# A change to a kernel

A Trainium2 kernel in raw Bass. Each change is traced through the code before it is run; then its result is given, and at the end why.

## The inputs

From the reference program:

~~~python
D_MODEL = 1024
BATCH = 1
SEQ = 512
DEPTH = 1
ATTN_HEADS = 8
HEAD_DIM = 64
ATTN_WIDTH = ATTN_HEADS * HEAD_DIM
CONV_WIDTH = D_MODEL - ATTN_WIDTH
CONV_KERNEL = 31
D_FF = 2816
FFN_KERNEL = 3
BLOCK_Q = 128
IN_WIDTH = 3 * ATTN_WIDTH + 2 * CONV_WIDTH
EPS = 1e-6
MIX_WIDTH = D_MODEL
HG_HEADS = 4
HG_DK = 128
HG_DV = 128
HG_KEY_WIDTH = HG_HEADS * HG_DK
HG_VAL_WIDTH = HG_HEADS * HG_DV
HG_CHUNK = 64
ATT_HEADS = 8
ATT_KV_HEADS = 2
ATT_GROUP = ATT_HEADS // ATT_KV_HEADS
ATT_HD = 64
ATT_Q_WIDTH = ATT_HEADS * ATT_HD
ATT_KV_WIDTH = ATT_KV_HEADS * ATT_HD
WINDOW = 128
ATT_BLOCK = 128
HG_COLS = 2 * HG_KEY_WIDTH + 2 * HG_VAL_WIDTH
ATT_COLS = ATT_Q_WIDTH + 2 * ATT_KV_WIDTH
IN_COLS = HG_COLS + ATT_COLS
CONV_W = 3
_drawn_inputs = setup_inputs
def setup_inputs(seed=0):
    out = dict(first_inputs(seed))
    for name, value in second_inputs(seed + 1).items():
        if name != "x":
            out[name + "_2"] = value
    return out
def setup_inputs(seed=0):
    import zlib
    import numpy as np
    out = dict(_drawn_inputs(seed))
    spreads = {}
    factors = {'norm1_g': 3.983,
     'q_norm_g': 8.0,
     'k_norm_g': 8.0,
     'conv_dw_b': 4.268,
     'conv_ln_g': 5.813,
     'conv_ln_b': 8.0,
     'norm2_g': 4.181,
     'ffn_dw_b': 8.0,
     'norm_mix_w_2': 3.323,
     'b_attn_2': 47.008,
     'hg_norm_w_2': 18.988,
     'sinks_2': 64.0,
     'norm_ffn_w_2': 12.406,
     'conv_b_2': 17.893,
     'final_norm_w_2': 22.957}
    for name, (base, spread) in spreads.items():
        noise = np.random.default_rng([zlib.crc32(name.encode()), seed]).standard_normal(out[name].shape)
        drawn = base * np.exp(spread * noise) if base else spread * noise
        out[name] = __import__('jax').numpy.asarray(drawn.astype(out[name].dtype))
    for name, factor in factors.items():
        out[name] = (out[name] * factor).astype(out[name].dtype)
    return out
~~~

## The kernel

This version passes the check below. Parts that the changes do not touch are left out, as marked.

~~~python
from contextlib import ExitStack
import concourse.bass as bass
from concourse import mybir
ALU = mybir.AluOpType
ACT = mybir.ActivationFunctionType
F32 = mybir.dt.float32
F32R = mybir.dt.float32r
I32 = mybir.dt.int32
AX = mybir.AxisListType
P = 128
SEQ = 512
TT = SEQ // P
DM = 1024
KD = DM // P
DFF = 2816
KF = DFF // P
# ... lines 17 to 22 left out
U_IN, U_OUT, U_UP, U_DOWN = 0, 20, 28, 72
TURN_BANK = (6, 7, 4, 5)
U_IN2, U_OUT2, U_UP2, U_DOWN2, U_END = 94, 116, 124, 168, 190
C_N1, C_N2, C_NM, C_NF = 0, 8, 16, 24
# ... lines 27 to 53 left out
):
    with ExitStack() as ctx:
        def sb(name, shape, dt=F32, stack=ctx):
            return stack.enter_context(nc.sbuf_tensor(name, shape, dt))
        def sem(name):
            return ctx.enter_context(nc.semaphore(name))
        xT = sb("xT", [P, KD, SEQ])
        h_hi = sb("h_hi", [P, KD, SEQ], F32R)
        h_lo = sb("h_lo", [P, KD, SEQ], F32R)
        w_raw = sb("w_raw", [P, 2, 2 * DM])
        w_hi = sb("w_hi", [P, 4, DM], F32R)
        w_lo = sb("w_lo", [P, 4, DM], F32R)
        ident = sb("ident", [P, P])
        ones = sb("ones", [P, P])
        par = sb("par", [P, 4, P])
        small = sb("small", [P, 64])
        stat, rstd, ss0, mhalf = (small[:, 4 * n:4 * n + 4] for n in range(4))
# ... lines 71 to 73 left out
        diag = sb("diag", [P, TT, P])
        htmp = sb("htmp", [P, 2, SEQ])
        rbs = sb("rbs", [P, SEQ])
        with ExitStack() as early:
            glu = sb("glu", [P, CT, PAD + SEQ + 2], stack=early)
            cy = sb("cy", [P, CT, SEQ], stack=early)
            qk = sb("qk", [P, 9, SEQ], stack=early)
            vtok = sb("vtok", [P, TT, SEQ], stack=early)
            sel = sb("sel", [P, 4, 32], stack=early)
            selT = sb("selT", [P, P], stack=early)
            nvar = sb("nvar", [P, 3, SEQ], stack=early)
            lnone = sb("lnone", [P, 32], stack=early)
            l32 = sb("l32", [P, P], stack=early)
            nmask = sb("nmask", [P, P], stack=early)
            nmask2 = sb("nmask2", [P, 2, P], F32R, stack=early)
            identr = sb("identr", [P, P], F32R, stack=early)
            ntri_f = sb("ntri_f", [P, P], stack=early)
            ntri = sb("ntri", [P, P], F32R, stack=early)
# ... lines 92 to 99 stand in the diff
        with ExitStack() as mid:
            m_hi = sb("m_hi", [P, 4, SEQ], F32R, stack=mid)
            m_lo = sb("m_lo", [P, 4, SEQ], F32R, stack=mid)
            kT = sb("kT", [P, 2, SEQ], stack=mid)
            vT = sb("vT", [P, SEQ], stack=mid)
            vt2 = sb("vt2", [P, TT, P], stack=mid)
            aq = sb("aq", [P, 4, SEQ], stack=mid)
            kk = sb("kk", [P, 4, SEQ], stack=mid)
            qq = sb("qq", [P, 4, SEQ], stack=mid)
            bb = sb("bb", [P, 4, SEQ], stack=mid)
            vh = sb("vh", [P, TT, SEQ], stack=mid)
# ... lines 111 to 114 left out
            with ExitStack() as sliding:
# ... lines 116 to 119 left out
            acc = sb("acc", [P, 2, TT, P], stack=mid)
# ... lines 121 to 124 left out
        with ExitStack() as late:
# ... lines 126 to 132 left out
        ps = ctx.enter_context(nc.psum_tensor("ps", [P, 8, SEQ], F32))
        s_raw = [sem(f"s_raw{n}") for n in range(2)]
        s_hi = sem("s_hi")
        s_lo = sem("s_lo")
        s_used = sem("s_used")
        s_const = sem("s_const")
        s_cdve = sem("s_cdve")
        s_prow = sem("s_prow")
        s_xin = [sem(f"s_xin{t}") for t in range(TT)]
        s_g1 = sem("s_g1")
        s_g1p = sem("s_g1p")
        s_xr = sem("s_xr")
# ... lines 145 to 154 stand in the diff
        s_sq = sem("s_sq")
        s_acc = sem("s_acc")
        s_stat = sem("s_stat")
        s_var = sem("s_var")
        s_rstd = sem("s_rstd")
        s_diag = sem("s_diag")
        s_rb = sem("s_rb")
        s_rbs = sem("s_rbs")
        s_scaled = sem("s_scaled")
        s_ht = sem("s_ht")
        s_hhi = sem("s_hhi")
        s_hlo = sem("s_hlo")
# ... lines 167 to 261 left out
        def tok(t, half):
            return xT[:, 4 * half:4 * half + 4, t * P:(t + 1) * P]
        def chunks(t):
            return t.rearrange("p (c n) -> p c n", n=P)
        def sqk(n):
            return (sq if n < 2 else htmp)[:, n % 2, :]
        def zslot(h):
            if h in (4, 5):
                return qk[:, 4:9, :].rearrange("p a n -> p (a n)")[:, (h - 4) * ZW:(h - 3) * ZW]
# ... lines 271 to 274 left out
        def unit_raw(u, down):
            pair = w_raw[:, (u // 2) % 2, :]
            if down:
                return pair.rearrange("p (c n) -> p c n", c=2)[:, u % 2, :]
            return pair.rearrange("p (k c n) -> p k c n", k=KD, c=2)[:, :, u % 2, :]
        def unit_view(t, u, down):
            w = t[:, u % 4, :]
            return w if down else w.rearrange("p (k n) -> p k n", k=KD)
# ... lines 283 to 286 left out
        def _(sp):
            def pair(p, src, at=None, first=False):
                slot = p % 2 if at is None else at
                if not first:
                    sp.wait_ge(s_lo, 2 * p - 2)
                sp.dma_start(w_raw[:, slot, :].rearrange("p (k n) -> p k n", n=src.shape[-1]),
                             src).then_inc(s_raw[slot], 16)
            def cols(w, c0):
                return w[0].rearrange("(k p) n -> p k n", p=P)[:, :, bass.ds(c0, 2 * P)]
            def rows(w, k0):
                return w[0].rearrange("(k p) n -> p k n", p=P)[:, bass.ds(k0, 2), :]
            for t in range(TT):
                sp.dma_start(xtok[:, t, :], x[0, t * P:(t + 1) * P, :]).then_inc(s_xin[t], 16)
            sp.dma_start(prow[C_N1:C_N1 + KD, 0, :], norm1_g.rearrange("l (c p) -> (l c) p", p=P)).then_inc(s_g1, 16)
# ... lines 301 to 306 stand in the diff
                          (C_CB, conv_dw_b), (C_LG, conv_ln_g), (C_LB, conv_ln_b), (C_LL, lb_logits_2),
                          (C_HG, hg_norm_w_2), (C_FB, ffn_dw_b), (C_FB2, conv_b_2), (C_BA, b_attn_2)):
                row(0, r0, a.rearrange("l (c p) -> (l c) p", p=P))
            for r0, a in ((C_QG, q_norm_g), (C_KG, k_norm_g)):
                row(0, r0, a, 0)
# ... lines 312 to 318 stand in the diff
            for n in range(4):
                pair(U_OUT // 2 + n, cols(w_out, 256 * n))
            def up(gate, val, v0, u0):
                with sp.Fori(0, NUP) as i:
                    pair(u0 // 2 + 2 * i, cols(gate, 256 * i), at=(u0 // 2) % 2)
                    pair(u0 // 2 + 1 + 2 * i, cols(val, v0 + 256 * i), at=(u0 // 2 + 1) % 2)
            def down(w, u0):
                pair(u0 // 2, rows(w, 0))
                with sp.Fori(0, 5) as i:
                    pair(u0 // 2 + 1 + 2 * i, rows(w, 4 * i + 2), at=(u0 // 2 + 1) % 2)
                    pair(u0 // 2 + 2 + 2 * i, rows(w, 4 * i + 4), at=(u0 // 2) % 2)
            up(w_up, w_up, DFF, U_UP)
            down(w_down, U_DOWN)
            for n, c0 in enumerate((2560, 2048, 2304, 512, 768, 0, 256, 1024, 1280, 1536, 1792)):
                pair(U_IN2 // 2 + n, cols(w_in_2, c0))
            for n in range(4):
                pair(U_OUT2 // 2 + n, cols(w_out_2, 256 * n))
            up(w_gate_2, w_up_2, 0, U_UP2)
            sp.dma_start(gfin, final_norm_w_2.rearrange("(l n) -> l n", l=1).to_broadcast([P, DM])).then_inc(s_gf, 16)
            down(w_down_2, U_DOWN2)
            for t in range(TT):
                for half in range(2):
                    if half == 0:
                        sp.wait_ge(s_fin, t + 1)
                    elif t < TT - 1:
# ... lines 344 to 350 left out
        def _(pool):
            pool.memset(ident[:], 0.0).then_inc(s_const, 1)
            pool.memset(ones[:], 1.0).then_inc(s_const, 1)
            pool.memset(mhalf[:], -0.5).then_inc(s_const, 1)
            pool.wait_ge(s_const, 3)
            pool.affine_select(out=ident[:], in_=ident[:], compare_op=ALU.not_equal, fill=1.0, base=0,
                               pattern=[[-1, P]], channel_multiplier=1).then_inc(s_const, 1)
            pool.memset(sel[:], 1.0).then_inc(s_const, 1)
# ... lines 359 to 373 left out
            for t in range(TT):
                pool.wait_ge(s_v0, t + 1)
                pool.tensor_tensor(rstd[:, t:t + 1], stat[:, t:t + 1], mhalf[:, t:t + 1], ALU.pow).then_inc(s_r0, 1)
            def rest(at, i=0):
                pool.wait_ge(s_hi, at + 4 * i + 1)
                down = is_down(at)
                pool.tensor_tensor(unit_view(w_lo, at, down), unit_raw(at, down),
                                   unit_view(w_hi, at, down).bitcast(F32), ALU.subtract).then_inc(s_lo, 1)
# ... lines 382 to 389 left out
            def inverse_root(n):
                pool.wait_ge(s_var, n)
                pool.tensor_tensor(rstd[:], stat[:], mhalf[:], ALU.pow).then_inc(s_rstd, 1)
            pool.wait_ge(s_lo, 2)
# ... lines 394 to 398 left out
            def add_squares(n, m):
# ... lines 400 to 402 left out
                pool.tensor_tensor(htmp[:, 0, :], htmp[:, 0, :], sq[:, m % 2, :], ALU.add).then_inc(s_acc, 1)
# ... lines 404 to 419 left out
            pool.wait_ge(s_used, U_IN2)
# ... lines 421 to 460 left out
            for t in range(TT):
                pool.wait_ge(s_var, 9 + t)
                pool.tensor_tensor(rstd[:, t:t + 1], stat[:, t:t + 1], mhalf[:, t:t + 1], ALU.pow).then_inc(s_rstd, 1)
                if t < TT - 1:
# ... lines 465 to 467 left out
        def _(act):
            def table(n):
                act.add_instruction(mybir.InstLoadActFuncSet(name=nc.get_next_instruction_name(),
                                                             act_func_set_id=n, ins=[], outs=[]))
            def lead(at, i=0):
                act.wait_ge(s_raw[(at // 2) % 2], 16 * (at // 4 + 1) + 16 * i)
                if at >= 4:
                    act.wait_ge(s_used, at + 4 * i - 3)
                down = is_down(at)
# ... lines 477 to 497 stand in the diff
                    act.activation(h_hi[:, k, :], htmp[:, k % 2, :], ACT.Copy).then_inc(s_hhi, 1)
            def gain_hi(n, gcol, u_out, ks):
                for k in ks:
                    act.wait_ge(s_x, 8 * (n - 1) + k + 1)
                    if k:
                        act.wait_ge(s_used, u_out)
                    act.activation(h_hi[:, k, :] if k else f_first[:, 0, :], xT[:, k, :], ACT.Copy,
                                   scale=par[:, 0, gcol + k:gcol + k + 1]).then_inc(s_hhi, 1)
# ... lines 506 to 512 stand in the diff
                        act.activation(glu[:, 2 * i + c - 2, PAD:PAD + SEQ], ps[:, c, :], ACT.Copy).then_inc(s_take, 1)
                    lead(u + 4)
            def take_qk(u, bank):
                act.wait_ge(s_used, u + 1)
                act.activation(qk[:, QK_TILE[u], :], ps[:, bank, :], ACT.Copy).then_inc(s_take, 1)
            def square_qk(u, n):
                act.wait_ge(s_take, n)
                act.activation(sqk(u % 4), qk[:, QK_TILE[u], :], ACT.Square).then_inc(s_qsq, 1)
            def scale_root(g):
# ... lines 522 to 524 left out
                act.activation(nvar[:, 1, :], nvar[:, 1, :], ACT.Exp, scale=-0.5).then_inc(s_qr, 1)
            def value(t):
                if t < TT - 1:
                    act.wait_ge(s_vt, t + 1)
                else:
                    act.wait_ge(s_used, 20)
                act.activation(vtok[:, t, :], ps[:, VALUE_BANK[t], :], ACT.Copy).then_inc(s_vc, 1)
            def front(h):
# ... lines 533 to 538 left out
                act.activation(z, z, ACT.Exp, scale=-1.0).then_inc(s_ab, 1)
# ... lines 540 to 544 left out
            def attended_hi(p):
                act.wait_ge(s_pv, p + 1)
                act.activation(h_hi[:, p, :], ps[:, 7, :], ACT.Copy).then_inc(s_mhi, 1)
            for u in range(8, 12):
                take_qk(u, u % 4)
                if u < 11:
                    lead(u + 4)
                square_qk(u, u + 1)
            lead(15)
# ... lines 554 to 593 left out
            for c in range(CT):
                act.wait_ge(s_lc, c + 1)
                act.activation(sqk(c), cy[:, c, :], ACT.Square).then_inc(s_lsq, 1)
# ... lines 597 to 599 left out
            act.activation(nvar[:, 2, :], ps[:, 6, :], ACT.Copy).then_inc(s_lpc, 1)
            weights(7)
            for c in range(CT):
                act.wait_ge(s_ly, c + 1)
                act.activation(cy[:, c, :], cy[:, c, :], ACT.Silu, scale=par[:, 0, C_LG + c:C_LG + c + 1],
                               bias=par[:, 0, C_LB + c:C_LB + c + 1]).then_inc(s_ls, 1)
            attended_hi(3)
            for c in range(CT):
                act.wait_ge(s_ls, c + 1)
                act.activation(h_hi[:, CT + c, :], cy[:, c, :], ACT.Copy).then_inc(s_chi, 1)
            def squares(n, m):
# ... lines 611 to 615 left out
                act.activation(sq[:, m % 2, :] if m else htmp[:, 0, :], xT[:, m, :], ACT.Square).then_inc(s_sq, 1)
# ... lines 617 to 626 left out
            def turned(c):
                for n in {1: (0, 1), 2: (2, 3), 4: (4, 5, 6, 7)}.get(c, ()):
                    act.wait_ge(s_tk, n + 1)
                    act.wait_ge(s_hlo, KD * 4)
                    act.activation(tok(n % 4, n // 4), chunks(ps[:, TURN_BANK[n % 4], :]), ACT.Copy).then_inc(s_tc, 1)
            def ffn(lay, u0, wcol, bcol):
                def quad(i, leads, wait=True, turn=lambda c: None):
                    j0 = KF * lay + 2 * i
                    def tap0(c):
                        act.activation(cv[:, c, :], ps[:, c, :], ACT.Identity,
                                       scale=par[:, 1 + lay, bass.ds(2 * KF + 2 * i + c, 1)],
                                       bias=par[:, 0, bass.ds(bcol + 2 * i + c, 1)]).then_inc(s_t0, 1)
# ... lines 639 to 641 left out
                    def hi(c):
                        act.wait_ge(s_gv, j0 + c + 1)
                        act.activation(a_hi[:, bass.ds(2 * i + c, 1), :].rearrange("p a n -> p (a n)"),
                                       cv[:, c, :], ACT.Copy).then_inc(s_ahi, 1)
                    for c in range(4):
                        act.wait_ge(s_used, u0 + 4 * i + c + 1)
# ... lines 648 to 662 left out
                else:
                    quad(0, lambda c: lead(u0 + 4 + c), wait=False)
# ... lines 665 to 667 left out
            def down(n, u0, more):
                with act.Fori(0, 4) as i:
                    for c in range(4):
                        act.wait_ge(s_used, u0 + 4 * i + c + 1)
# ... lines 672 to 675 left out
                if more:
                    for m in range(KD):
                        squares(n, m)
                        act.activation(u_hi[:, m, :], xT[:, m, :], ACT.Copy,
                                       scale=par[:, 0, C_NM + m:C_NM + m + 1]).then_inc(s_uhi, 1)
# ... lines 681 to 687 left out
            def take(n, out_ap, in_ap, func=ACT.Copy, **kw):
                act.wait_ge(s_used, U_IN2 + n + 1)
# ... lines 690 to 710 left out
            act.activation(vt2[:].rearrange("p t n -> p (t n)"), ps[:, 6, :], ACT.Copy).then_inc(s_vt2, 1)
            def o_hi(n):
                b, g = n // 2, n % 2
                act.wait_ge(s_po, n + 1)
                act.activation(m_hi[:, 2 * g:2 * g + 2, b * P:(b + 1) * P],
                               ps[:, 6, 0:2 * P].rearrange("p (j q) -> p j q", j=2), ACT.Copy).then_inc(s_ohi, 1)
            def exponentials(n):
# ... lines 718 to 720 left out
                for a in range(4):
                    act.activation(p[:, a, lo:], p[:, a, lo:], ACT.Exp, bias=w[:, 1, a:a + 1],
                                   accum_out=w[:, 3, a:a + 1]).then_inc(s_pe, 1)
# ... lines 724 to 726 left out
            for n in range(8):
# ... lines 728 to 739 left out
                for half in range(1 if n < 2 else 0, 2):
# ... lines 741 to 743 left out
                    act.activation(pT[:, n % 2, half, :], ps[:, 6 + half, :], ACT.Copy).then_inc(s_pT, 1)
# ... lines 745 to 760 left out
            def after(i):
                j, lv = i // 8, i % 8
                if lv == 2:
# ... lines 764 to 766 left out
                    act.activation(htmp[:, j % 2, :], ps[:, 6, :], ACT.Copy).then_inc(s_oc, 1)
                    act.wait_ge(s_oc, 2 * j + 1)
                    act.activation(sq[:, j % 2, :], htmp[:, j % 2, :], ACT.Square).then_inc(s_oc, 1)
            def copy_between(j):
# ... lines 771 to 773 left out
                act.activation(off[:, j % 2, 0:4, :].rearrange("p c n -> p (c n)"), ps[:, 6, :], ACT.Copy).then_inc(s_ofc, 1)
                act.activation(off[:, j % 2, 4:6, :].rearrange("p c n -> p (c n)"), ps[:, 7, 0:2 * P], ACT.Copy).then_inc(s_ofc, 1)
            for i in range(32):
# ... lines 777 to 786 left out
                if i in FILL:
                    t = FILL.index(i)
                    if t < 3:
                        act.wait_ge(s_vh, t + 1)
                        act.activation(vh[:, t, :], ps[:, t, :], ACT.Copy).then_inc(s_take2, 1)
                    elif t == 3:
                        act.wait_ge(s_used, U_IN2 + 18)
                        act.activation(vh[:, t, :], ps[:, t, :], ACT.Copy).then_inc(s_take2, 1)
                    else:
                        take(14 + t, aq[:, t - 4, :], ps[:, t - 4, :])
                if i in UNIT_LEAD:
                    lead(UNIT_LEAD[i])
# ... lines 799 to 803 left out
            for j in range(4):
                act.wait_ge(s_g2, j + 1)
                act.activation(h_hi[:, j, :], kk[:, j, :], ACT.Copy).then_inc(s_g2hi, 1)
# ... lines 807 to 809 left out
            def token_squares(t, half):
# ... lines 811 to 813 left out
                act.activation(chunks(cv[:, half, :]), tok(t, half), ACT.Square, scale=1.0 / 32.0,
                               accum_out=ssf[:, 2 * t + half:2 * t + half + 1]).then_inc(s_ssf, 1)
            def token_scaled(t):
                act.wait_ge(s_rstd, 9 + t)
                act.activation(chunks(obuf[:, 2 * t + 1, :]), tok(t, 1), ACT.Copy, scale=rstd[:, t:t + 1]).then_inc(s_rs, 1)
            for t in range(TT):
# ... lines 820 to 825 left out
            act.activation(obuf[:, 7, :], obuf[:, 7, :], ACT.Copy, scale=rstd[:, 3:4]).then_inc(s_fin3, 1)
        @block.vector
        def _(dve):
            counts = {}
            def link(ins, s, base=0):
                counts[s] = counts.get(s, base) + 1
                ins.then_inc(s, 1)
                dve.wait_ge(s, counts[s])
            def raw(n):
                t, half = n // 2, n % 2
                dve.wait_ge(s_xr, n + 1)
                dve.tensor_copy(xT[:, 4 * half:4 * half + 4, t * P:(t + 1) * P], chunks(ps[:, n % 4, :])).then_inc(s_xT, 1)
# ... lines 838 to 846 stand in the diff
            raw(2)
            raw(3)
# ... lines 849 to 872 stand in the diff
            dve.tensor_copy(identr[:], ident[:]).then_inc(s_cdve, 1)
            dve.tensor_copy(nmask2[:], nmask[:, None, :].to_broadcast([P, 2, P])).then_inc(s_cdve, 1)
# ... lines 875 to 885 stand in the diff
                                  rstd[:, :, None].to_broadcast([P, TT, P]), ALU.mult).then_inc(s_diag, 1)
            def variance(src, div):
                dve.tensor_scalar(stat[:], src, 1.0 / div, EPS, ALU.mult, ALU.add).then_inc(s_var, 1)
            def normalize(n, rb_n, gcol, bank):
                def rest(k):
                    dve.wait_ge(s_hhi, KD * n + k + 1)
                    dve.tensor_tensor(h_lo[:, k, :], htmp[:, k % 2, :], h_hi[:, k, :].bitcast(F32),
                                      ALU.subtract).then_inc(s_hlo, 1)
                dve.wait_ge(s_rb, rb_n)
                for k in range(KD):
                    if k >= 2:
                        dve.wait_ge(s_hlo, KD * n + k - 1)
                    dve.scalar_tensor_tensor(htmp[:, k % 2, :], xT[:, k, :], par[:, 0, gcol + k:gcol + k + 1],
                                             ps[:, bank, :], ALU.mult, ALU.mult).then_inc(s_ht, 1)
                    if k >= 1:
                        rest(k - 1)
                rest(KD - 1)
            def gain_lo(n, gcol, ks):
                for k in ks:
                    hi, lo = (h_hi[:, k, :], h_lo[:, k, :]) if k else (f_first[:, 0, :], f_first[:, 1, :])
                    dve.wait_ge(s_hhi, KD * n + k + 1)
                    dve.scalar_tensor_tensor(lo, xT[:, k, :], par[:, 0, gcol + k:gcol + k + 1],
                                             hi.bitcast(F32), ALU.mult, ALU.subtract).then_inc(s_hlo, 1)
# ... lines 909 to 915 left out
            def tap(i, n, c):
                j = 2 * i + c
                total = ps[:, 6 + c, :] if i == 0 else cy[:, j, :]
                if n == 0:
                    dve.tensor_scalar(total, glu[:, j, 0:SEQ], par[:, 3, j:j + 1],
                                      par[:, 0, C_CB + j:C_CB + j + 1], ALU.mult, ALU.add).then_inc(s_tap, 1)
                    return
                dve.wait_ge(s_tap, 2 * CK * i + 2 * n + c - 1)
                dve.scalar_tensor_tensor(cy[:, j, :] if n == PAD else total, glu[:, j, n:n + SEQ],
                                         par[:, 3, 4 * n + j:4 * n + j + 1], total,
# ... lines 926 to 945 left out
            def head(h):
# ... lines 947 to 952 left out
                dve.tensor_tensor(sp_lo[:, h % 2, :], z, sp_hi[:, h % 2, :].bitcast(F32),
                                  ALU.subtract).then_inc(s_spl, 1)
            def attended_lo(p):
                dve.wait_ge(s_mhi, p + 1)
                dve.tensor_tensor(h_lo[:, p, :], ps[:, 7, :], h_hi[:, p, :].bitcast(F32),
                                  ALU.subtract).then_inc(s_mlo, 1)
# ... lines 959 to 966 left out
            dve.wait_ge(s_cdve, 5)
# ... lines 968 to 972 left out
            dve.wait_ge(s_lo, 18)
# ... lines 974 to 997 left out
            for c in range(CT):
                dve.tensor_tensor(cy[:, c, :], cy[:, c, :], ps[:, 6, :], ALU.subtract).then_inc(s_lc, 1)
# ... lines 1000 to 1009 left out
            for c in range(CT):
                dve.wait_ge(s_chi, c + 1)
                dve.tensor_tensor(h_lo[:, CT + c, :], cy[:, c, :], h_hi[:, CT + c, :].bitcast(F32),
                                  ALU.subtract).then_inc(s_clo, 1)
            def residual(m, bank, sem, value):
                dve.wait_ge(sem, value)
                dve.tensor_tensor(xT[:, m, :], xT[:, m, :], ps[:, bank, :], ALU.add).then_inc(s_x, 1)
# ... lines 1017 to 1022 left out
            def norm_later(n, rb_n, gcol, lay):
# ... lines 1024 to 1030 left out
                dve.tensor_copy(rbs[:], ps[:, 5, :]).then_inc(s_rbs, 1)
# ... lines 1032 to 1037 left out
            def ffn(lay):
                def quad(i):
                    j0 = KF * lay + 2 * i
                    def scaled(c):
                        dve.wait_ge(s_used, (U_UP2 if lay else U_UP) + 4 * i + c + 1)
                        dve.tensor_tensor(ps[:, c, :], ps[:, c, :], rbs[:], ALU.mult).then_inc(s_scaled, 1)
# ... lines 1044 to 1059 left out
                    for c in range(2):
                        dve.wait_ge(s_ahi, j0 + c + 1)
                        dve.tensor_tensor(a_lo[:, bass.ds(2 * i + c, 1), :].rearrange("p a n -> p (a n)"),
                                          cv[:, c, :],
                                          a_hi[:, bass.ds(2 * i + c, 1), :].rearrange("p a n -> p (a n)").bitcast(F32),
                                          ALU.subtract).then_inc(s_alo, 1)
# ... lines 1066 to 1068 left out
            def raw_lo(k):
                dve.wait_ge(s_uhi, k + 1)
                dve.scalar_tensor_tensor(u_lo[:, k, :], xT[:, k, :], par[:, 0, C_NM + k:C_NM + k + 1],
                                         u_hi[:, k, :].bitcast(F32), ALU.mult, ALU.subtract).then_inc(s_ulo, 1)
# ... lines 1073 to 1089 left out
            dve.tensor_copy(rbs[:], ps[:, 5, :]).then_inc(s_kv, 1)
            dve.wait_ge(s_kv, 1)
            for n in range(2):
                dve.wait_ge(s_used, U_IN2 + n + 1)
                dve.tensor_tensor(ps[:, n, :], ps[:, n, :], rbs[:], ALU.mult).then_inc(s_kv, 1)
            l0, l1 = (par[:, 0, C_LL + 4 * r:C_LL + 4 * r + 4] for r in range(2))
            dve.wait_ge(s_par, 2)
# ... lines 1097 to 1099 left out
            def o_lo(n):
                b, g = n // 2, n % 2
                dve.wait_ge(s_ohi, n + 1)
                dve.tensor_tensor(m_lo[:, 2 * g:2 * g + 2, b * P:(b + 1) * P],
                                  ps[:, 6, 0:2 * P].rearrange("p (j q) -> p j q", j=2),
                                  m_hi[:, 2 * g:2 * g + 2, b * P:(b + 1) * P].bitcast(F32),
                                  ALU.subtract).then_inc(s_olo, 1)
# ... lines 1107 to 1142 left out
            for n in range(8):
# ... lines 1144 to 1148 left out
                dve.tensor_tensor(p[:, :, lo:], p[:, :, lo:],
                                  w[:, 5, :, None].to_broadcast([P, 4, 2 * P - lo]), ALU.mult).then_inc(s_p, 1)
# ... lines 1151 to 1161 left out
            def exponents(i):
# ... lines 1163 to 1168 left out
                dve.tensor_tensor(e[:, :, 1, :], b[:, :, 1, :], middle, ALU.subtract).then_inc(s_dif, 1)
# ... lines 1170 to 1174 left out
            def collect(i):
# ... lines 1176 to 1185 left out
                if lv == 0:
                    dve.tensor_tensor(d, src, ident[:, None, :].to_broadcast([P, TT, P]), ALU.mult).then_inc(s_cp, 1)
                else:
                    dve.copy_predicated(d, lmask[:, lv - 1:lv, :].to_broadcast([P, TT, P]), src).then_inc(s_cp, 1)
            def decays(j):
# ... lines 1191 to 1193 left out
                dve.tensor_tensor(kd[:, j % 2], b[:, 0:3, P - 1:P].to_broadcast([P, 3, P]), b[:, 0:3, :],
                                  ALU.subtract).then_inc(s_of, 1)
# ... lines 1196 to 1245 left out
            def gated_lo(j):
                dve.wait_ge(s_g2hi, j + 1)
                dve.tensor_tensor(h_lo[:, j, :], kk[:, j, :], h_hi[:, j, :].bitcast(F32),
                                  ALU.subtract).then_inc(s_g2lo, 1)
# ... lines 1250 to 1264 left out
            def summed(t, half):
# ... lines 1266 to 1268 left out
                else:
                    dve.wait_ge(s_used, U_END)
# ... lines 1271 to 1305 left out
            dve.tensor_scalar(obuf[:, 6, :], obuf[:, 6, :], rstd[:, 3:4], None, ALU.mult).then_inc(s_fin, 1)
        @block.tensor
        def _(pe):
            def unit_mms(bank, at, k, first, last, used=False, own=False, raw=False):
                whi, wlo = (unit_view(w, at, False)[:, k, :] for w in (w_hi, w_lo))
                hi, lo = (u_hi[:, k, :], u_lo[:, k, :]) if raw else (h_hi[:, k, :], h_lo[:, k, :])
                if own and k == 0:
                    hi, lo = f_first[:, 0, :], f_first[:, 1, :]
                pe.matmul(ps[:, bank, :], whi, hi, start=first, stop=False, skip_group_check=True)
                pe.matmul(ps[:, bank, :], whi, lo, start=False, stop=False, skip_group_check=True)
                mm = pe.matmul(ps[:, bank, :], wlo, hi, start=False, stop=last, skip_group_check=True)
                if used:
                    mm.then_inc(s_used, 1)
            def unit(at, bank, i=0, own=False):
                pe.wait_ge(s_lo, at + 4 * i + 1)
                for k in range(KD):
                    unit_mms(bank, at, k, k == 0, k == KD - 1, used=(k == KD - 1), own=own)
            def pair_first(at, n, banks, before=None, raw=False, own=False):
                pe.wait_ge(s_lo, at + 2)
                for k in range(KD):
# ... lines 1326 to 1329 left out
                    else:
                        pe.wait_ge(s_hlo, KD * n + k + 1)
                    for c in range(2):
                        unit_mms(banks[c], at + c, k, k == 0, k == KD - 1, used=(k == KD - 1), own=own, raw=raw)
            pe.wait_ge(s_const, 4)
            for n in range(2 * TT):
                t, half = n // 2, n % 2
                if half == 0:
                    pe.wait_ge(s_xin[t], 16)
                if n >= 4:
                    pe.wait_ge(s_xT, n - 3)
                for f in range(4):
                    m = 4 * half + f
                    mm = pe.transpose(ps[:, n % 4, f * P:(f + 1) * P], xtok[:, t, m * P:(m + 1) * P], ident[:])
                mm.then_inc(s_xr, 1)
# ... lines 1345 to 1384 stand in the diff
            def values(t, done, ks=range(KD), bank=None):
                bank = t if bank is None else bank
                for k in ks:
                    for n, (a, w) in enumerate(((h_hi, w_hi), (h_lo, w_hi), (h_hi, w_lo))):
                        rhs = w[:, :, k * P:(k + 1) * P]
                        mm = pe.matmul(ps[:, bank, :].rearrange("p (s n) -> p s n", n=P), a[:, k, t * P:(t + 1) * P], rhs,
                                       start=(k == 0 and n == 0), stop=(k == KD - 1 and n == 2), skip_group_check=True)
                if ks[-1] == KD - 1:
                    mm.then_inc(done, 1) if t < TT - 1 else mm.then_inc(s_used, 4)
            def statistics(g, bank):
                pe.wait_ge(s_qsq, 4 * g + 4)
                for n in range(4):
                    mm = pe.matmul(ps[32 * n:32 * n + 32, bank, :], sel[:, n, :], sqk(n), start=True, stop=True,
                                   skip_group_check=True)
                mm.then_inc(s_qst, 1)
            def spread_scale(n):
# ... lines 1401 to 1406 left out
                pe.matmul(ps[:, SCALE_BANK[n], :], selT[row:row + 32, :], nvar[row:row + 32, 1, :],
                          start=True, stop=True, skip_group_check=True).then_inc(s_qb, 1)
            def scores(heads):
# ... lines 1410 to 1412 left out
                for b in range(4):
                    for h in heads:
                        j, lo = h // 2, 64 * (h % 2)
                        pe.matmul(zps(h)[:, ZOFF[b]:ZOFF[b] + ZLEN[b]], qk[lo:lo + 64, K_TILE[j], b * P:(b + 1) * P],
                                  qk[lo:lo + 64, Q_TILE[j], b * P:SEQ], start=(b != 3), stop=False, skip_group_check=True)
                for h in heads:
                    for at, n in ((0, 1), (ZOFF[3], 2), (ZOFF[2], 1)):
                        mm = pe.matmul(zps(h)[:, at:at + n * P], identr[:], nmask2[:, 0:n, :].rearrange("p a n -> p (a n)"),
                                       start=False, stop=False, skip_group_check=True)
# ... lines 1422 to 1432 left out
            def outputs(p):
# ... lines 1434 to 1436 left out
                for b in range(4):
                    for h in (2 * p, 2 * p + 1):
                        lo = 64 * (h % 2)
                        mm = pe.matmul(ps[lo:lo + 64, 7, b * P:SEQ], vtok[:, b, h * 64:(h + 1) * 64],
                                       zslot(h)[:, ZOFF[b]:ZOFF[b] + ZLEN[b]], start=(b == 0), stop=(b == 3),
                                       skip_group_check=True)
# ... lines 1443 to 1448 left out
            def part(u, bank, ks):
                pe.wait_ge(s_lo, U_IN + u + 1)
                for k in ks:
                    unit_mms(bank, U_IN + u, k, k == 0, k == KD - 1, used=(k == KD - 1))
            def mix(m, ks, first, last):
                pe.wait_ge(s_lo, U_OUT + m + 1)
                for k in ks:
                    unit_mms(OUT_BANK[m], U_OUT + m, k, first and k == ks[0], last and k == ks[-1],
                             used=(last and k == ks[-1]))
            def value_rows(t, ks=range(KD)):
                if ks[0] == 0:
                    pe.wait_ge(s_lo, 20)
# ... lines 1461 to 1467 left out
            def channel_sums(weight, src, sem):
                for c in range(CT):
                    mm = pe.matmul(ps[32 * c:32 * c + 32, 6, :], weight, src(c), start=True, stop=True,
                                   skip_group_check=True)
# ... lines 1472 to 1477 left out
            pe.wait_ge(s_cdve, 6)
# ... lines 1479 to 1515 left out
            pe.matmul(ps[:, 6, :], l32[:], nvar[:, 0, :], start=True, stop=True, skip_group_check=True).then_inc(s_mean, 1)
# ... lines 1517 to 1564 left out
            def ffn(lay, u0, n, rb_n):
# ... lines 1566 to 1570 left out
                pe.wait_ge(s_lo, u0 + 3)
# ... lines 1572 to 1589 left out
            def down(lay, u0):
                def product(at, k, m, first=False):
                    whi, wlo = (unit_view(w, at, True) for w in (w_hi, w_lo))
                    if lay:
                        hi, lo = a_hi[:, k, :], a_lo[:, k, :]
                        t, cols = m // 2, slice(SEQ * (m % 2), SEQ * (m % 2 + 1))
                        for a, w, st in ((hi, whi, first), (lo, whi, False), (hi, wlo, False)):
                            mm = pe.matmul(ps[:, (m + 4) % 8, :], a[:, t * P:(t + 1) * P], w[:, cols], start=st, stop=False,
                                           skip_group_check=True)
                        return mm
                    hi, lo = (a[:, bass.ds(k, 1), :].rearrange("p a n -> p (a n)") for a in (a_hi, a_lo))
                    for w, a, st in ((whi, hi, first), (whi, lo, False), (wlo, hi, False)):
                        mm = pe.matmul(ps[:, (m + 4) % 8, :], w[:, m * P:(m + 1) * P], a, start=st, stop=False,
                                       skip_group_check=True)
                    return mm
                def ktile(at, k, i=0, first=False):
                    pe.wait_ge(s_lo, at + 4 * i + 1)
# ... lines 1607 to 1613 left out
                    mm.then_inc(s_used, 1)
# ... lines 1615 to 1626 left out
                pe.wait_ge(s_lo, u0 + KF)
                pe.wait_ge(s_alo, KF * (lay + 1))
                for m in range(KD):
                    for k in (KF - 2, KF - 1):
                        mm = product(u0 + k, k, m)
                        if m == KD - 1:
                            mm.then_inc(s_used, 1)
# ... lines 1634 to 1676 left out
            def sliding_outputs(n):
                b, g = n // 2, n % 2
                pe.wait_ge(s_pT, n + 1 if n < 2 else 2 * n)
                first = 1 if n < 2 else 0
# ... lines 1681 to 1690 left out
            for n in range(8):
# ... lines 1692 to 1694 left out
                pe.wait_ge(s_lo, U_IN2 + 6 + n + 1)
# ... lines 1696 to 1752 left out
            def unit2(m, ks, first, last):
                for k in ks:
                    t_hi, t_lo, at = (h_hi, h_lo, k) if k < 4 else (m_hi, m_lo, k - 4)
                    whi, wlo = (unit_view(w, U_OUT2 + m, False)[:, k, :] for w in (w_hi, w_lo))
# ... lines 1757 to 1759 left out
                if last:
                    mm.then_inc(s_used, 1)
            def attention_part(m):
                pe.wait_ge(s_take2, 19 + m)
                pe.wait_ge(s_lo, U_OUT2 + m + 1)
                unit2(m, (4, 5, 6, 7), True, False)
            def fill(i):
# ... lines 1767 to 1774 left out
                if t < 4:
                    if i == 0:
                        pe.wait_ge(s_lo, U_IN2 + 18)
                    pe.wait_ge(s_take2, 10 + t + 1)
                    values(t, s_vh, ks)
                else:
                    at = U_IN2 + 14 + t
                    pe.wait_ge(s_lo, at + 1)
# ... lines 1783 to 1839 left out
~~~

## The check

Each version is built for the chip and then run in the instruction-level simulator with its race detector on. The run must end, and the outputs must be finite and agree with the reference within bounds. A version can fail by a data race, a semaphore race, a deadlock, NaN or inf, wrong values, a read of memory that it has not written, or a refusal by the build. The simulator fills memory that was never written with NaN and refuses most reads of bytes that still belong to an earlier tile.

## Change 1, to the kernel above

~~~diff
--- before.py
+++ after.py
@@ -92,8 +92,10 @@
             nones = sb("nones", [P, P], F32R, stack=early)
             with ExitStack() as start:
                 xtok = sb("xtok", [P, TT, DM], stack=start)
-                xs = sb("xs", [P, TT, DM], stack=start)
+                r_hi = sb("r_hi", [P, KD, SEQ], F32R, stack=start)
                 prow = sb("prow", [P, 4, P], stack=start)
+            with ExitStack() as reuse:
+                r_lo = sb("r_lo", [P, KD, SEQ], F32R, stack=reuse)
             zl = sb("zl", [P, 4, ZW], stack=early)
             sp_hi = sb("sp_hi", [P, 2, ZW], F32R, stack=early)
             sp_lo = sb("sp_lo", [P, 2, ZW], F32R, stack=early)
@@ -145,10 +147,15 @@
         s_xTa = sem("s_xTa")
         s_v0 = sem("s_v0")
         s_r0 = sem("s_r0")
-        s_xs = sem("s_xs")
+        s_dg0 = sem("s_dg0")
+        s_rb0 = sem("s_rb0")
+        s_rbs0 = sem("s_rbs0")
+        s_rhi = sem("s_rhi")
+        s_rlo = sem("s_rlo")
+        s_ht0 = sem("s_ht0")
+        s_rw = sem("s_rw")
         s_pp = sem("s_pp")
         s_par = sem("s_par")
-        s_xp = sem("s_xp")
         s_xT = sem("s_xT")
         s_ss0 = sem("s_ss0")
         s_x = sem("s_x")
@@ -301,6 +308,7 @@
             A0, B0, V0 = 1536, 2048, 1024
             in_cols = [B0, A0, B0 + 256, A0 + 256, 0, 512, 256, 768, V0, V0 + 256]
             pair(0, cols(w_in, in_cols[0]), first=True)
+            pair(1, cols(w_in, in_cols[1]), first=True)
             def row(t, r0, src, c0=0):
                 sp.dma_start(prow[r0:r0 + src.shape[0], t, c0:c0 + src.shape[1]], src).then_inc(s_prow, 16)
             for r0, a in ((C_N2, norm2_g), (C_NM, norm_mix_w_2), (C_NF, norm_ffn_w_2),
@@ -312,7 +320,6 @@
                 row(0, r0, a, 64)
             for t, a in ((1, ffn_dw_w), (2, conv_w_2), (3, conv_dw_w)):
                 row(t, 0, a.rearrange("l k (c p) -> (l k c) p", p=P))
-            pair(1, cols(w_in, in_cols[1]), first=True)
             sp.dma_start(sinkb[:], sinks_2.to_broadcast([P, 8])).then_inc(s_sink, 16)
             for n in range(2, len(in_cols)):
                 pair(n, cols(w_in, in_cols[n]))
@@ -477,21 +484,29 @@
                 act.activation(unit_view(w_hi, at, down), unit_raw(at, down), ACT.Copy).then_inc(s_hi, 1)
             for t in range(TT):
                 act.wait_ge(s_xin[t], 16)
-                act.activation(xs[:, t, :], xtok[:, t, :], ACT.Square, accum_out=ss0[:, t:t + 1]).then_inc(s_ss0, 1)
-            lead(0)
+                act.activation(qk[:, 2 * t:2 * t + 2, :].rearrange("p a n -> p (a n)"), xtok[:, t, :],
+                               ACT.Square, accum_out=ss0[:, t:t + 1]).then_inc(s_ss0, 1)
             for half in range(2):
                 act.wait_ge(s_xr, 2 * TT - 1 + half)
                 act.activation(xT[:, 4 * half:4 * half + 4, (TT - 1) * P:], chunks(ps[:, 2 + half, :]),
                                ACT.Copy).then_inc(s_xTa, 1)
             act.wait_ge(s_par, 1)
+            act.wait_ge(s_xT, 6)
+            act.wait_ge(s_xTa, 2)
             for k in range(KD):
                 if k == 1:
+                    lead(0)
+                if k == 2:
                     lead(1)
-                act.wait_ge(s_xp, k + 1)
-                act.activation(h_hi[:, k, :], ps[:, 4 + k % 4, :], ACT.Copy,
-                               scale=par[:, 0, C_N1 + k:C_N1 + k + 1]).then_inc(s_hhi, 1)
+                act.activation(r_hi[:, k, :], xT[:, k, :], ACT.Copy,
+                               scale=par[:, 0, C_N1 + k:C_N1 + k + 1]).then_inc(s_rhi, 1)
+            act.wait_ge(s_rb0, 1)
+            act.activation(rbs[:], ps[:, 5, :], ACT.Copy).then_inc(s_rbs0, 1)
             lead(2)
             lead(3)
+            for k in range(KD):
+                act.wait_ge(s_ht0, k + 1)
+                act.activation(h_hi[:, k, :], htmp[:, k % 2, :], ACT.Copy).then_inc(s_hhi, 1)
             def norm_hi(n):
                 for k in range(KD):
                     act.wait_ge(s_ht, k + 1)
@@ -506,7 +521,10 @@
             for i in range(2):
                 for c in range(4):
                     u = 4 * i + c
-                    act.wait_ge(s_used, u + 1)
+                    if u < 2:
+                        act.wait_ge(s_rw, u + 1)
+                    else:
+                        act.wait_ge(s_used, u + 1)
                     if c < 2:
                         act.activation(cy[:, 2 * i + c, :], ps[:, c, :], ACT.Sigmoid).then_inc(s_take, 1)
                     else:
@@ -838,9 +856,6 @@
             def token_variance(t):
                 dve.wait_ge(s_ss0, t + 1)
                 dve.tensor_scalar(stat[:, t:t + 1], ss0[:, t:t + 1], 1.0 / DM, EPS, ALU.mult, ALU.add).then_inc(s_v0, 1)
-            def token_scale(t):
-                dve.wait_ge(s_r0, t + 1)
-                dve.tensor_scalar(xs[:, t, :], xtok[:, t, :], rstd[:, t:t + 1], None, ALU.mult).then_inc(s_xs, 1)
             raw(0)
             raw(1)
             token_variance(0)
@@ -849,24 +864,43 @@
             token_variance(1)
             dve.wait_ge(s_g1p, 1)
             dve.tensor_copy(par[:, 0, 0:KD], ps[:, 7, 0:KD]).then_inc(s_par, 1)
-            token_scale(0)
             token_variance(2)
             raw(4)
-            token_scale(1)
             token_variance(3)
             raw(5)
-            token_scale(2)
-            token_scale(3)
+            dve.wait_ge(s_r0, TT)
+            dve.tensor_tensor(diag[:], ident[:, None, :].to_broadcast([P, TT, P]),
+                              rstd[:, :, None].to_broadcast([P, TT, P]), ALU.mult).then_inc(s_dg0, 1)
             def rest(at):
                 dve.wait_ge(s_hi, at + 1)
                 dve.tensor_tensor(unit_view(w_lo, at, False), unit_raw(at, False),
                                   unit_view(w_hi, at, False).bitcast(F32), ALU.subtract).then_inc(s_lo, 1)
+            dve.wait_ge(s_xTa, 2)
             for k in range(KD):
-                if k < 2:
-                    rest(k)
+                if k in (1, 2):
+                    rest(k - 1)
+                dve.wait_ge(s_rhi, k + 1)
+                dve.scalar_tensor_tensor(r_lo[:, k, :], xT[:, k, :], par[:, 0, C_N1 + k:C_N1 + k + 1],
+                                         r_hi[:, k, :].bitcast(F32), ALU.mult, ALU.subtract).then_inc(s_rlo, 1)
+            def normalized_lo(k):
                 dve.wait_ge(s_hhi, k + 1)
-                dve.scalar_tensor_tensor(h_lo[:, k, :], ps[:, 4 + k % 4, :], par[:, 0, C_N1 + k:C_N1 + k + 1],
-                                         h_hi[:, k, :].bitcast(F32), ALU.mult, ALU.subtract).then_inc(s_hlo, 1)
+                dve.tensor_tensor(h_lo[:, k, :], htmp[:, k % 2, :], h_hi[:, k, :].bitcast(F32),
+                                  ALU.subtract).then_inc(s_hlo, 1)
+            def rescale(u):
+                dve.wait_ge(s_used, u + 1)
+                dve.wait_ge(s_rbs0, 1)
+                dve.tensor_tensor(ps[:, u, :], ps[:, u, :], rbs[:], ALU.mult).then_inc(s_rw, 1)
+            dve.wait_ge(s_rbs0, 1)
+            for k in range(KD):
+                if k >= 2:
+                    dve.wait_ge(s_hlo, k - 1)
+                dve.scalar_tensor_tensor(htmp[:, k % 2, :], xT[:, k, :], par[:, 0, C_N1 + k:C_N1 + k + 1],
+                                         rbs[:], ALU.mult, ALU.mult).then_inc(s_ht0, 1)
+                if k >= 1:
+                    normalized_lo(k - 1)
+            normalized_lo(KD - 1)
+            for u in range(2):
+                rescale(u)
             dve.wait_ge(s_const, 14)
             dve.tensor_copy(ntri[:], ntri_f[:]).then_inc(s_cdve, 1)
             dve.tensor_scalar(nones[:], ones[:], -1.0, None, ALU.mult).then_inc(s_cdve, 1)
@@ -875,11 +909,11 @@
             for t, n in enumerate(PROWS):
                 c = KD if t == 0 else 0
                 dve.wait_ge(s_pp, len(PROWS))
-                dve.tensor_copy(par[:, t, c:n], ps[:, 3, t * P + c:t * P + n]).then_inc(s_par, 1)
+                dve.tensor_copy(par[:, t, c:n], ps[:, 4, t * P + c:t * P + n]).then_inc(s_par, 1)
             dve.wait_ge(s_par, 5)
             dve.tensor_scalar(gq8[:], par[:, 0, C_QG:C_QG + 1], 0.125, None, ALU.mult).then_inc(s_cdve, 1)
             dve.wait_ge(s_pp, len(PROWS) + 1)
-            dve.tensor_copy(selT[:], ps[:, 5, 0:P]).then_inc(s_cdve, 1)
+            dve.tensor_copy(selT[:], ps[:, 6, 0:P]).then_inc(s_cdve, 1)
             def spread(n):
                 dve.wait_ge(s_rstd, n)
                 dve.tensor_tensor(diag[:], ident[:, None, :].to_broadcast([P, TT, P]),
@@ -1345,40 +1379,39 @@
                 if n == 3:
                     pe.wait_ge(s_g1, 16)
                     pe.transpose(ps[:, 7, 0:KD], prow[C_N1:C_N1 + KD, 0, :], ident[0:KD, 0:KD]).then_inc(s_g1p, 1)
-            def scaled_transposes(m):
-                if m == 3:
-                    pe.wait_ge(s_par, 1)
-                if m >= 4:
-                    pe.wait_ge(s_hlo, m - 3)
-                for t in range(TT):
-                    if m == 0:
-                        pe.wait_ge(s_xs, t + 1)
-                    mm = pe.transpose(ps[:, 4 + m % 4, t * P:(t + 1) * P], xs[:, t, m * P:(m + 1) * P], ident[:])
-                mm.then_inc(s_xp, 1)
-            for m in range(4):
-                scaled_transposes(m)
             def spread(n, bank):
                 pe.wait_ge(s_diag, n)
                 pe.matmul(ps[:, bank, :], ones[:], diag[:].rearrange("p t n -> p (t n)"),
                           start=True, stop=True, skip_group_check=True).then_inc(s_rb, 1)
-            pe.wait_ge(s_lo, 1)
+            def first_pair():
+                for k in range(KD):
+                    pe.wait_ge(s_rlo, k + 1)
+                    for c in range(2):
+                        if k == 0:
+                            pe.wait_ge(s_lo, c + 1)
+                        whi, wlo = (unit_view(w, U_IN + c, False)[:, k, :] for w in (w_hi, w_lo))
+                        for w, a, st in ((whi, r_hi, k == 0), (whi, r_lo, False), (wlo, r_hi, False)):
+                            mm = pe.matmul(ps[:, c, :], w, a[:, k, :], start=st, stop=(k == KD - 1 and w is wlo),
+                                           skip_group_check=True)
+                        if k == KD - 1:
+                            mm.then_inc(s_used, 1)
+                    if k == 1:
+                        pe.wait_ge(s_dg0, 1)
+                        pe.matmul(ps[:, 5, :], ones[:], diag[:].rearrange("p t n -> p (t n)"),
+                                  start=True, stop=True, skip_group_check=True).then_inc(s_rb0, 1)
+            pe.wait_ge(s_xT, 6)
+            pe.wait_ge(s_xTa, 2)
+            first_pair()
+            pe.wait_ge(s_lo, 4)
             for k in range(KD):
                 pe.wait_ge(s_hlo, k + 1)
                 for c in range(2):
-                    if k == 0 and c == 1:
-                        pe.wait_ge(s_lo, 2)
-                    unit_mms(c, U_IN + c, k, k == 0, k == KD - 1, used=(k == KD - 1))
-                if k < 4:
-                    scaled_transposes(k + 4)
-            pe.wait_ge(s_xTa, 2)
+                    unit_mms(2 + c, U_IN + 2 + c, k, k == 0, k == KD - 1, used=(k == KD - 1))
             pe.wait_ge(s_prow, 16 * NPROW)
             for t, n in enumerate(PROWS):
-                pe.transpose(ps[:, 3, t * P:t * P + n], prow[0:n, t, :], ident[0:n, 0:n]).then_inc(s_pp, 1)
+                pe.transpose(ps[:, 4, t * P:t * P + n], prow[0:n, t, :], ident[0:n, 0:n]).then_inc(s_pp, 1)
             pe.wait_ge(s_const, 14)
-            pe.transpose(ps[:, 5, 0:P], sel[:].rearrange("p a n -> p (a n)"), ident[:]).then_inc(s_pp, 1)
-            unit(U_IN + 2, 2)
-            pe.wait_ge(s_par, 5)
-            unit(U_IN + 3, 3)
+            pe.transpose(ps[:, 6, 0:P], sel[:].rearrange("p a n -> p (a n)"), ident[:]).then_inc(s_pp, 1)
             for u in range(4, 12):
                 pe.wait_ge(s_take, u - 3)
                 unit(U_IN + u, u % 4)
~~~

### Trace

1. The diff, in order.
   - SBUF: `xs` becomes `r_hi` (16 KiB). `r_lo` (16 KiB) opens in `reuse`, after `start` closes.
   - Semaphores: seven added, `s_xs` and `s_xp` removed.
   - SP: `pair(1)` is issued earlier.
   - ACT: squares land in `qk`. `r_hi` comes from `xT`, `rbs` from bank 5, and `h_hi` from `htmp`. Units 0 and 1 are taken after `s_rw`.
   - DVE: `token_scale` goes. `diag`, `r_lo`, `htmp`, `h_lo` and `rescale` of banks 0 and 1 arrive. Parameters are read from bank 4, and `selT` from bank 6.
   - PE: scaled transposes go. `first_pair` uses banks 0, 1 and 5, units 2 and 3 use banks 2 and 3, and the transposes move to banks 4 and 6.

2. Space. `xs` is 4*1024*4 = 16384 bytes and `r_hi` is 8*512*4 = 16384, so `prow` stays at +32 KiB. `r_lo` covers exactly the 16384 bytes of `xtok`, below `zl`, so the peak does not grow.

3. Is `xtok` finished when `r_lo` is written? Its readers are the ACT squares and the PE transposes. DVE passes `dve.wait_ge(s_ss0, t + 1)` for t = 0..3. It also waits `s_xTa` 2, which ACT raises after `s_xr` 7 and 8, so all eight transpose groups are complete. The overlay is ordered against both readers.

4. Scratch in `qk`. For t = 0 slots 0..1 are written, for t = 3 slots 6..7, of nine. Each merged view has 1024 contiguous elements, matching `xtok[:, t, :]`. Later `take_qk` rewrites them on ACT after waits on PE results that descend from `s_ss0`. Nothing printed reads the squares.

5. `r_hi` at k = 0. ACT waits `s_par` 1, `s_xT` 6 and `s_xTa` 2. DVE issues raw 0..5, exactly six increments, and ACT itself copies transposes 6 and 7. The `s_xTa` wait also covers ACT reading its own writes. All of `xT` and the gain columns exist.

6. `r_lo`. DVE waits `s_rhi` k+1, and its first value follows ACT's waits on `s_xT` and `s_par`. This orders DVE's reads of its own `xT` and `par` writes too, which matters because the Trainium skill (VectorE: DVE Perf Modes) says the drain does not make a same-engine read after write safe.

7. Can the interleaving stall?
   - ACT: r_hi[0], lead(0), r_hi[1], lead(1), r_hi[2], and so on to 7.
   - DVE: r_lo[0], rest(0) on `s_hi` 1, r_lo[1], rest(1) on `s_hi` 2, r_lo[2], to 7.
   - PE: `s_rlo` 1, `s_lo` 1, unit 0; `s_lo` 2, unit 1. After k = 1 it waits `s_dg0`, issued by DVE before this loop.
   - `s_dg0` needs `s_r0` 4, which Pool gives from `s_v0` 1..4.
   - The leads need `s_raw[0]` 16 from the first pair.
   Every wait points to earlier work. At k = 7 `s_used` becomes 1, then 2.

8. Broadcast. `diag` is ready through `s_dg0`. `ident` and `ones` are ordered by PE's wait on `s_const` 4, which reaches DVE through `s_xr`. The bank 5 product raises `s_rb0`, ACT copies it to `rbs`, and DVE waits `s_rbs0`. With `ones` stationary and a diagonal moving operand, every partition receives rstd per token, the needed scale.

9. Normalised operands. `htmp` slots alternate. At k = 2 DVE waits `s_hlo` 1, so ACT has read slot 0 and DVE's subtraction is complete. At k = 7 it waits `s_hlo` 6, which covers item 5 in slot 1. `normalized_lo(k)` waits `s_hhi` k+1, which descends from `s_ht0` k+1. `s_hhi` and `s_hlo` still end at 8, so later offsets of `KD * n` stay valid.

10. Does lead(2) after `s_rb0` close a cycle? PE reaches that product after needing `s_lo` 2, `s_rlo` 2 and `s_dg0` 1. Pool waits `s_lo` 2, and PE's wait for `s_lo` 4 follows `first_pair`. Lines 394 to 398 are left out; the printed waits show no back edge. SP pair 2 needs `s_lo` 2 and pair 3 needs 4, with pair 1 already issued. `s_lo` still has DVE's two increments before Pool's.

11. Banks 0 and 1. PE starts after `s_xT` 6, so raw(4) and raw(5) have read them. Then `s_used` u+1 leads to `rescale(u)`, `s_rw` u+1, ACT Sigmoid, and `s_take` u+1. Unit 4 waits `s_take` 1 and unit 5 waits 2. For u = 2, ACT waits `s_used` 3, which PE raises on bank 2 at k = 7. Since rstd depends only on the token column, scaling after the projection equals scaling the rows first. Each of units 0 and 1 is scaled once, while units 2 and above read normalised `h_hi` and `h_lo`.

12. Banks 2 and 3. PE's wait on `s_xTa` 2 covers ACT's reads. The removed `pe.wait_ge(s_par, 5)` protected parameters in bank 3, which now lie in bank 4. Units 4..11 use banks 0..3. The next printed wait is `s_cdve` 6: ntri, nones, identr, nmask2, gq8 and selT make six, so it follows the bank 4 and bank 6 reads. Lines 1472 to 1476 and 1479 on are partly hidden.

13. Bank 6 later receives DVE's first taps. DVE waits `s_pp` for the sel transpose and reads bank 6 before any tap is issued. The pair is a read followed by a write on one engine; DVE's own wait on `s_glu` 2 in `gate(0)` lies between them. Bank 7's gain copy waits `s_g1p`.

14. Operand rules. PSUM is touched by PE, ACT and DVE only, with float32. `rescale` has one PSUM input and one SBUF input, each starting at partition 0. The new float32r tiles are written by ACT and DVE in that dtype. `w is wlo` is true on the third product only, so stop is set at its end.

15. Reuse of `r_hi` and `r_lo` by `zl`, `sp_hi` and `sp_lo` comes with attention, after PE's `s_used` for units 0 and 1 and after DVE's `s_rlo`. Whether a hidden line still names `xs` cannot be seen. The net gain of five semaphores cannot be totalled against the 256 on the core, of which some are reserved.

16. Weighing: no printed path yields a fault. The riskiest new access is `r_lo` over `xtok`, closed by `dve.wait_ge(s_xTa, 2)` with the `s_ss0` waits; next is moving parameters to bank 4. The forecast is that the version passes, with the remaining doubt in the hidden bank users.

Verdict before the run: it passes the check (chance of passing: 82 in 100).

### Result

The version passed the check.

## Why change 1 passed

A near version failed with a data race:

~~~text
PsumBankConflict: PSUM bank conflict (core 0): Activation READ(ps) and the earlier DVE READ(ps) both use PSUM bank 5, partitions 0-31, and nothing orders them: the earlier instruction is DVE instruction #24 and engine Activation is only synchronized with DVE instructions through #16.
[cut]
~~~

From that version to this one:

~~~diff
--- before.py
+++ after.py
@@ -891,10 +891,10 @@
                 dve.wait_ge(s_rbs0, 1)
                 dve.tensor_tensor(ps[:, u, :], ps[:, u, :], rbs[:], ALU.mult).then_inc(s_rw, 1)
-            dve.wait_ge(s_rb0, 1)
+            dve.wait_ge(s_rbs0, 1)
             for k in range(KD):
                 if k >= 2:
                     dve.wait_ge(s_hlo, k - 1)
                 dve.scalar_tensor_tensor(htmp[:, k % 2, :], xT[:, k, :], par[:, 0, C_N1 + k:C_N1 + k + 1],
-                                         ps[:, 5, :], ALU.mult, ALU.mult).then_inc(s_ht0, 1)
+                                         rbs[:], ALU.mult, ALU.mult).then_inc(s_ht0, 1)
                 if k >= 1:
                     normalized_lo(k - 1)
~~~

The delicate place is PSUM bank 5. PE spreads `rstd` into it and raises `s_rb0`. ACT then evacuates it with `act.activation(rbs[:], ps[:, 5, :], ACT.Copy).then_inc(s_rbs0, 1)`.

In the near version DVE waited on the same `s_rb0` and its multiply read `ps[:, 5, :]`. One PE increment released both engines into one bank, and nothing ordered the two reads. The message says this: Activation READ and DVE READ, bank 5, DVE instruction #24, with Activation synchronized only through #16. The message names no source lines. The pair is likely the `rbs` copy and one of the `htmp` multiplies.

Here DVE executes `dve.wait_ge(s_rbs0, 1)` and multiplies by `rbs[:]`. The new operand takes DVE out of bank 5, and the new wait orders its SBUF read after ACT's write. The new wait alone would already put DVE's read of bank 5 after ACT's, so the operand change is not needed for that ordering. The new operand does need the new wait, since the old wait would leave the `rbs` read unordered (neither half was run alone).

The deciding rule comes from the message and the Trainium skill's PSUM page: two engines on one bank and quadrant need ordering even when both only read. That page reports wrong data and a collision error for such reads on trn2. This pass settles nothing about the chip.

The trace in hindsight. The forecast was right. Step 8 holds the deciding facts, "ACT copies it to `rbs`, and DVE waits `s_rbs0`", but it treats them as data readiness. It never asks whether two engines read bank 5 together, and step 16 ranks `r_lo` and bank 4 as the main risks instead.

Step 2 is false in "below `zl`". Both `start` and `reuse` close before `zl` is allocated, so `zl` begins at the same base as `xtok` and `r_lo`, as step 15's reuse implies. The peak claim survives.

Steps 10, 12 and 15 rested partly on left-out lines. The pass settles their doubts for the simulator: no back edge through the hidden Pool lines, no harmful hidden user of banks 4 or 6, no surviving use of `xs`, and enough semaphores.

To carry over. When a PSUM result is copied to SBUF by one engine and used by another, check whether both are released by the producer's semaphore and read the same bank, since two reads also conflict. The consumer is safe when it waits on the copy's semaphore and reads the copy.
